# A change to a kernel

A Trainium2 kernel in raw Bass. Each change is traced through the code before it is run; then its result is given, and at the end why.

## The inputs

From the reference program:

~~~python
D_MODEL = 1024
BATCH = 1
SEQ = 256
DEPTH = 2
GRID_W = 64
CTX_LEN = 256
HEAD_DIM = 64
A_HEADS = (D_MODEL // HEAD_DIM) // 2
A_KV_HEADS = 2
A_WIDTH = A_HEADS * HEAD_DIM
B_HEADS = (D_MODEL // HEAD_DIM) // 2
B_WIDTH = B_HEADS * HEAD_DIM
DECAY_LORA = 64
ICLR_LORA = 64
GATE_LORA = 128
C_HEADS = D_MODEL // HEAD_DIM
C_KV_HEADS = 4
C_WIDTH = C_HEADS * HEAD_DIM
WINDOW = 128
Q_BLOCK = 128
D_FF = 2816
N_MOD = 9
ROPE_THETA = 10000.0
EPS = 1e-6
GN_EPS = 64e-5
NEG_BIG = -1e30
A_COLS = A_WIDTH + 2 * A_KV_HEADS * HEAD_DIM
A_SPLITS = (A_WIDTH, A_WIDTH + A_KV_HEADS * HEAD_DIM)
RWKV_COLS = 3 * B_WIDTH + 2 * DECAY_LORA + 2 * ICLR_LORA + GATE_LORA
RWKV_SPLITS = (B_WIDTH, 2 * B_WIDTH, 3 * B_WIDTH, 3 * B_WIDTH + 2 * DECAY_LORA,
               3 * B_WIDTH + 2 * DECAY_LORA + 2 * ICLR_LORA)
EVEN_COLS = A_COLS + RWKV_COLS
ODD_COLS = C_WIDTH + 2 * C_KV_HEADS * HEAD_DIM
ODD_SPLITS = (C_WIDTH, C_WIDTH + C_KV_HEADS * HEAD_DIM)
ATTN_QBLOCK = 128
def setup_inputs(seed=0):
    out = dict(first_inputs(seed))
    for name, value in second_inputs(seed + 1).items():
        if name != "x":
            out[name + "_2"] = value
    return out
def setup_inputs(seed=0):
    import zlib
    import numpy as np
    out = dict(_drawn_inputs(seed))
    spreads = {}
    factors = {'q_gain': 8.0,
     'k_gain': 8.0,
     'rwkv_w2': 4.206,
     'rwkv_k_k': 6.811,
     'rwkv_k_a': 4.948,
     'rwkv_gn_w': 8.0,
     'rwkv_gn_b': 8.0,
     'sink': 8.0,
     'l0_norm_2': 5.519,
     'l0_b_mod_2': 3.897,
     'l0_mla_q_norm_2': 8.0,
     'l0_mla_w_uq_2': 4.408,
     'l0_mla_kv_norm_2': 8.0,
     'l0_mlstm_conv_b_2': 64.0,
     'l0_mlstm_b_i_2': 63.922,
     'l0_mlstm_norm_2': 6.803,
     'l1_norm_2': 3.949,
     'l1_b_mod_2': 4.035,
     'l1_gla_norm_2': 8.0,
     'l1_na_rpb_2': 8.0}
    for name, (base, spread) in spreads.items():
        noise = np.random.default_rng([zlib.crc32(name.encode()), seed]).standard_normal(out[name].shape)
        drawn = base * np.exp(spread * noise) if base else spread * noise
        out[name] = __import__('jax').numpy.asarray(drawn.astype(out[name].dtype))
    for name, factor in factors.items():
        out[name] = (out[name] * factor).astype(out[name].dtype)
    return out
~~~

## The kernel

This version passes the check below. Parts that the changes do not touch are left out, as marked.

~~~python
from contextlib import ExitStack
import numpy as np
import concourse.bass as bass
from concourse import mybir
F32 = mybir.dt.float32
F32R = mybir.dt.float32r
I32 = mybir.dt.int32
ALU = mybir.AluOpType
ACT = mybir.ActivationFunctionType
AX = mybir.AxisListType
P = 128
D = 1024
KT = D // P
TC = 256
T = 2 * TC
TT = T // P
DFF = 2816
FT = DFF // P
GRID_W = 64
HD = 64
EPS, GN_EPS = 1e-6, 64e-5
NEG = -1e30
DECAY_C = float(np.exp(-0.5))
RING = 4
# ... lines 25 to 48 left out
LN_EXP = "natural_log_exp_and_others"
# ... lines 50 to 68 left out
DONE_AT, _ = offsets(MULTIPLIED)
SPLIT_AT, _ = offsets([(stage, n) for stage, (_, n) in DONE_AT.items()
# ... lines 71 to 74 left out
FIRST_AT, _ = offsets([(stage, gpsimd_splits(stage)) for stage in FIRST_SPLITS])
VECTOR_SPLIT_AT, _ = offsets([(stage, n - gpsimd_splits(stage)) for stage, (_, n) in SPLIT_AT.items()])
EARLY = -1
NORMS = [(ALL, 0, KT, 2, 0), (ALL, 3 * KT, 4 * KT, 2, 1), (ALL, 6 * KT, 7 * KT, 4, 2),
         (ALL, 72, 72 + KT, 2, 3), (ALL, 72 + 3 * KT, 72 + 4 * KT, 2, 4), (LAT, 72 + 6 * KT, 72 + 7 * KT, 4, 5),
         (ALL, 144, 144 + KT, 2, 7), (ALL, 168, 168 + KT, 4, 8)]
GAIN_NORMS = [("fgain", 0, 6), ("fn", 4, 9)]
# ... lines 82 to 111 left out
    return sum(len(attention_pairs(which)) for which in ATTENTIONS[:a])
def build(nc, xin, ctx2, condrows, stream_k, stream_f, vecs, consts, tables, small, nabias, out):
    VO, NV = offsets(VECS)
    CO, NCST = offsets(CONSTS)
    TO, _ = offsets(TABLES)
    SO, NS = offsets(SMALL)
    with ExitStack() as ctx:
# ... lines 119 to 130 left out
        BIG = sb("projections", [P, 30, T])
        WORK = sb("work", [P, 28, T])
# ... lines 133 to 137 left out
        MODS = sb("modulation", [P, 192, 2])
# ... lines 139 to 143 left out
        epsb = sb("epsilons", [P, 4])
        banks = ctx.enter_context(nc.psum_tensor("bank", [P, 8, 512], F32))
        pb = [banks[:, i, :] for i in range(8)]
        EXTRA = sb("extra_tiles", [P, 4, T])
# ... lines 148 to 151 left out
        def V(name, i=0, n=1):
            return vec[:, VO[name][0] + i:VO[name][0] + i + n]
        def C(name, i=0, n=None):
            o, w = CO[name]
            return cst[:, o + i:o + i + (w if n is None else n)]
        def TAB(name, i=0, n=None):
            first = {"cosme": "cosme", "sinme": "cosme", "cosmo": "cosme", "sinmo": "cosme", "cosmk": "cosme",
                     "sinmk": "cosme", "ident64": "reset"}.get(name, name)
            o, w = TO[name][0] - TO[first][0] + 3 * T, TO[name][1]
            return SPARE[:, :, :].rearrange("p a t -> p (a t)")[:, o + i:o + i + (w if n is None else n)]
# ... lines 162 to 182 left out
        slab_done = sem("slab_multiplied")
# ... lines 184 to 191 left out
        tables_loaded = sem("tables_loaded")
# ... lines 193 to 206 left out
        heads_ready = sem("heads_ready")
        values_ready = sem("values_by_token_ready")
# ... lines 209 to 218 left out
        def take(pe, n, i=None, per=0):
            full = 16 * (n // RING + 1)
            pe.wait_ge(slot_full[n % RING], full if i is None else i * (16 * per // RING) + full)
            return ring[:, n % RING, :]
# ... lines 223 to 298 left out
        def mod_place(dve, lo, i=None):
            o = VO["bmod0"][0] + lo
            at = slice(lo, lo + 4) if i is None else bass.ds(i * 4 + lo, 4)
            bias = vec[:, o:o + 4] if i is None else vec[:, bass.ds(i * 4 + o, 4)]
# ... lines 303 to 378 left out
        def norm_scalar(act, n, stage, x_ready=None, x0=0):
            cols, shift, scale, bank, place = NORMS[n]
# ... lines 381 to 393 left out
            for kt in range(KT):
                act.wait_ge(scaled, place * KT + kt + 1)
                if kt % 2:
                    for s, p, q in segments(cols):
                        act.activation(NORMED[:, kt, p:q], NORMED[:, kt, p:q], ACT.Identity,
                                       bias=MODS[:, shift + kt, s:s + 1])
                    act.drain()
                    act.activation(H_HI[:, kt, a:b], NORMED[:, kt, a:b], ACT.Copy).then_inc(modulated, 1)
                else:
                    for s, p, q in segments(cols):
                        ins = act.activation(H_HI[:, kt, p:q], NORMED[:, kt, p:q], ACT.Identity,
                                             bias=MODS[:, shift + kt, s:s + 1])
# ... lines 406 to 426 left out
        def norm_vector(dve, n, stage):
            cols, shift, scale, bank, place = NORMS[n]
# ... lines 429 to 456 left out
        def gain_norm_scalar(act, g, x_ready, x0):
            _, bank, place = GAIN_NORMS[g]
# ... lines 459 to 462 left out
        def gain_norm_vector(dve, g):
            gain, bank, place = GAIN_NORMS[g]
# ... lines 465 to 471 left out
        def linear_copied(p, m):
            who = linear_copier(p, m)
            return copied[who], linear_copies_before(p, who) + sum(linear_copier(p, k) == who for k in range(m + 1))
        def linear_tensor(pe, p, between=None, beside=None):
            stage, n, norm = LINEARS[p]
            def product(m, i, cols):
                a, b = cols
                c = VECTOR_SPLIT_AT[stage][0] + m
                pe.wait_ge(split_ready, c if i is None else i * 4 + c)
                if linear_bank(p, m) == 7:
                    if m > 4:
                        pe.wait_ge(q_rotated, m - 4)
                else:
                    c = linear_copies_before(p, m % 2) - 2 + m // 2 + 1
                    pe.wait_ge(copied[m % 2], c if i is None else i * 2 + c)
                for kt in range(KT):
                    mm = split_product(pe, pb[linear_bank(p, m)][:, a:b], EARLY if m == 2 else m, kt, H_HI[:, kt, a:b], H_LO[:, kt, a:b],
                                       kt == 0, kt == KT - 1)
                mm.then_inc(slab_done, 1)
            for who in range(2):
                pe.wait_ge(copied[who], linear_copies_before(p, who) - 1)
            first_products(pe, stage, norm, LINEAR_RUNS[p][0][1])
            run = 0
            for r, (steps, cols) in enumerate(LINEAR_RUNS[p]):
                m = max(run, 2)
                while m < run + steps and m < 4:
                    product(m, None, cols)
                    if beside is not None:
                        next(beside, None)
                    m += 1
                turns = 0 if beside is not None else max(0, run + steps - m) // 4
                if turns:
                    with pe.Fori(0, turns) as i:
                        for k in range(4):
                            product(m + k, i, cols)
                for k in range(m + 4 * turns, run + steps):
                    product(k, None, cols)
                    if beside is not None:
                        next(beside, None)
                run += steps
                if between is not None:
                    between(r)
            if beside is not None:
                for _ in beside:
                    pass
        def linear_steps(eng, p, step, beside=None):
# ... lines 518 to 540 left out
        def linear_scalar(act, p, beside=None):
            stage, n, _ = LINEARS[p]
            n0, p0 = SLAB_AT[stage][0], DONE_AT[stage][0]
            def step(m, i, cols):
                a, b = cols
                act.wait_ge(slab_done, p0 + m + 1 if i is None else i * 4 + (p0 + m + 1))
                if i is not None or 0 < m < n - 2:
                    split_hi(act, m, n0 + m + 2, D, i, 4)
                if linear_copier(p, m) == 0:
                    act.activation(linear_out(linear_place(p, m), i, a, b), pb[linear_bank(p, m)][:, a:b], ACT.Copy,
                                   scale=linear_scale(p, m)).then_inc(copied[0], 1)
            linear_steps(act, p, step, beside)
        def linear_vector(dve, p, beside=None):
            stage, n, _ = LINEARS[p]
            n0, p0, s0 = SLAB_AT[stage][0], DONE_AT[stage][0], SPLIT_AT[stage][0]
            def step(m, i, cols):
                a, b = cols
                if i is not None or 0 < m < n - 2:
                    split_lo(dve, m, n0 + m + 2, s0 + m + 3 if i is None else i * 4 + (s0 + m + 3))
                if linear_copier(p, m):
                    dve.wait_ge(slab_done, p0 + m + 1 if i is None else i * 4 + (p0 + m + 1))
                    out = linear_out(linear_place(p, m), i, a, b)
                    if linear_scale(p, m) == 1.0:
                        dve.tensor_copy(out, pb[m % 4][:, a:b]).then_inc(copied[1], 1)
                    else:
                        dve.tensor_scalar(out, pb[m % 4][:, a:b], linear_scale(p, m), None, ALU.mult).then_inc(copied[1], 1)
            linear_steps(dve, p, step, beside)
        def all_copied(eng, p, who):
            eng.wait_ge(copied[who], linear_copies_before(p + 1, who))
# ... lines 570 to 576 left out
        def residual_tensor(pe, r):
            stage, (a, b), _ = RESIDUALS[r]
            s0 = VECTOR_SPLIT_AT[stage][0]
            _, OUT_HI, OUT_LO = mixer_output(r)
# ... lines 581 to 591 left out
        def residual_scalar(act, r):
# ... lines 593 to 595 left out
            OUT, OUT_HI, _ = mixer_output(r)
# ... lines 597 to 628 left out
        def ffn_tensor(pe, f):
# ... lines 630 to 648 left out
            with pe.Fori(0, KT // 4) as i:
                for k in range(4):
                    pe.wait_ge(ffn_added, i * 4 + (f * KT + k + 1))
                    t = 0
                    for part, n in enumerate(OUT_PARTS):
# ... lines 654 to 661 left out
                        mm.then_inc(slab_done, 1)
# ... lines 663 to 667 left out
        def ffn_scalar(act, f):
# ... lines 669 to 671 left out
            def turn(i, n, p, t, each, first, last):
                for k in range(4):
                    j = k // 2
                    act.wait_ge(slab_done, counted(i, p + k + 1, 4))
# ... lines 676 to 679 left out
                    if k % 2:
                        act.wait_ge(hidden, counted(i, 2 + f * FT + t + j + 1, 2))
                        act.activation(hidden_tile(t + j, i, a, b), HIDDEN[:, j, a:b], ACT.Copy).then_inc(hidden_hi, 1)
                    else:
                        act.wait_ge(hidden, counted(i, 1 + f * FT + t + j + 1, 2))
                        act.activation(GATE[:, a:b], pb[2 * j][:, a:b], ACT.Silu).then_inc(gated, 1)
# ... lines 686 to 691 left out
            for s in range(2, len(slabs)):
                act.wait_ge(slab_done, p1 + s - 1)
# ... lines 694 to 696 left out
        def ffn_vector(dve, f):
# ... lines 698 to 700 left out
            def turn(i, n, p, t, each, first, last):
                for k in range(4):
                    j = k // 2
                    if k % 2:
                        dve.drain()
                        dve.wait_ge(slab_done, counted(i, p + k + 1, 4))
# ... lines 707 to 726 left out
            for s in range(2, len(slabs) + 2):
# ... lines 728 to 736 left out
                if (s - 1) % len(OUT_PARTS) == 0:
                    kt = (s - 1) // len(OUT_PARTS) - 1
                    dve.wait_ge(slab_done, p1 + s - 1)
# ... lines 740 to 744 left out
        def attention_operands(which, t, b, qt):
# ... lines 746 to 751 left out
            if which == "mla":
                return WORK[:, 2 * t + b, q], (EXTRA if b else WORK[:, 8:12, :])[:, t, :], t * P + HD * b
# ... lines 754 to 772 left out
        def attend_tensor(pe, a):
            which, u0 = ATTENTIONS[a], pairs_before(a)
            pairs = attention_pairs(which)
            n = len(pairs)
            pe.wait_ge(heads_ready, a + 1)
# ... lines 778 to 783 stand in the diff
                    nk = len(key_tiles(which, qt)) * P
                    if it >= 2:
                        pe.wait_ge(probs_ready, u0 + it - 1)
                    for b in range(2):
                        q, k, _ = attention_operands(which, t, b, qt)
# ... lines 789 to 791 left out
                if 0 <= u < n:
# ... lines 793 to 795 left out
                    for b in range(2):
                        for i in range(len(key_tiles(which, pairs[u][1]))):
                            mm = pe.transpose(pb[4 + b][:, tok(i)], attention_probs(which, u)[:, b, tok(i)], C("ident"))
# ... lines 799 to 814 left out
                yield
        def attend_vector(dve, a):
# ... lines 817 to 819 left out
            if which == "odd":
                dve.wait_ge(tables_loaded, 16 * 2)
            if which == "na":
                dve.wait_ge(nab_loaded, 16)
            for it in range(n + 4):
                if it < n:
# ... lines 826 to 833 left out
                    if which == "na":
                        bias = WORK[:, 0:8, :].rearrange("p a (b k) -> p (a b) k", k=TC)[:, 2 * it:2 * it + 2, :]
# ... lines 836 to 873 left out
        def attend_scalar(act, a):
# ... lines 875 to 877 left out
            for it in range(n + 4):
                u = it - 4
                if 0 <= u < n and which == "odd":
                    t, qt = pairs[u]
                    act.wait_ge(mixed, u0 + u + 1)
                    act.activation(BIG[:, t, qt * P:qt * P + P], pb[6][:, 0:P], ACT.Copy).then_inc(mixed_copied, 1)
                    if qt == 3:
                        act.drain()
                        act.activation(mixer_output(1)[1][:, t, TC:T], BIG[:, t, TC:T], ACT.Copy).then_inc(mixer_hi, 1)
                if it < n:
# ... lines 888 to 893 left out
                    if which == "odd":
                        first = 0 if qt == 3 else 1
                        act.activation(st[:, 2 + first:4, :], st[:, first:2, :], ACT.Exp)
                    for b in range(2):
                        ins = act.activation(attention_probs(which, it)[:, b, 0:nk], pb[2 * (it % 2) + b][:, 0:nk], ACT.Exp,
                                             bias=st[:, 0, b:b + 1], accum_out=st[:, 4, b:b + 1])
# ... lines 900 to 908 left out
        qk_squared, qk_summed, qk_rooted = sem("head_or_rank_squared"), sem("head_or_rank_squares_summed"), sem("head_or_rank_rms_ready")
        qk_normed, qk_turned = sem("head_or_rank_normed"), sem("head_rotated_half_ready")
        values_turned = sem("values_transposed")
        q_turned, q_rotated, k_turned = sem("query_half_ready"), sem("queries_rotated"), sem("key_half_ready")
        RANKS = 5
        rope_spread = sem("mla_key_positions_spread")
        q_copied, k_copied, v_copied = sem("mla_query_copied"), sem("mla_key_copied"), sem("mla_value_copied")
        mq_turned, mq_rotated, mk_turned = sem("mla_query_half_ready"), sem("mla_queries_rotated"), sem("mla_key_half_ready")
        def rotate(dve, jobs, scale, scratch, turned, late=False):
            for i, (x, bank, cos, sin) in enumerate(jobs):
                tmp = scratch[:, i, :]
                dve.scalar_tensor_tensor(out=tmp[:, 0:TC], in0=x[:, TC:T], scalar=scale, in1=cos, op0=ALU.mult,
                                         op1=ALU.mult)
                dve.wait_ge(turned, i + 1)
                dve.scalar_tensor_tensor(out=tmp[:, TC:T], in0=bank[:, TC:T], scalar=scale, in1=sin, op0=ALU.mult,
                                         op1=ALU.mult)
            dve.drain()
            for i, (x, _, _, _) in enumerate(jobs):
                if late:
                    dve.tensor_tensor(x[:, TC:TC + P], scratch[:, i, P:TC], scratch[:, i, TC + P:T], ALU.add)
                else:
                    dve.tensor_tensor(x[:, TC:T], scratch[:, i, 0:TC], scratch[:, i, TC:T], ALU.add)
        def turn_values(pe, src, n, bank0):
            for tt in range(TT):
                for j in range(n):
                    mm = pe.transpose(pb[bank0 + tt][:, j * P:(j + 1) * P], src[:, j, tt * P:(tt + 1) * P], C("ident"))
            return mm
        def even_heads_scalar(act):
# ... lines 937 to 940 left out
            for i in range(5):
                act.wait_ge(qk_summed, i + 1)
                act.activation(WORK[:, 20 + i, :], pb[i][:, :], ACT.Ln, bias=epsb[:, 1:2] if i < 4 else epsb[:, 0:1],
                               scale=1.0 if i < 4 else 1.0 / HD)
            act.drain()
            for i in range(5):
                act.activation(pb[i][:, :], WORK[:, 20 + i, :], ACT.Exp, scale=-0.5).then_inc(qk_rooted, 1)
            act.wait_ge(values_turned, 1)
            act.activation(BIG[:, 28, :], pb[5][:, :], ACT.Copy).then_inc(values_ready, 1)
            for n in range(2):
                wkv_decays_scalar(act, n)
        def even_heads_tensor(pe):
# ... lines 953 to 955 left out
            for i in range(5):
                pe.wait_ge(qk_squared, i + 1)
                pe.matmul(pb[i][:, :], C("blk"), WORK[:, 20 + i, :], start=True, stop=True).then_inc(qk_summed, 1)
            for tt in range(TT):
                mm = pe.transpose(pb[5][:, tt * P:(tt + 1) * P], BIG[:, EVEN_Q + 5, tt * P:(tt + 1) * P], C("ident"))
            mm.then_inc(values_turned, 1)
            for i in range(5):
                pe.wait_ge(qk_normed, i + 1)
                pe.matmul(pb[i][:, TC:T], C("rot"), BIG[:, EVEN_Q + i, TC:T], start=True, stop=True).then_inc(qk_turned, 1)
        def even_heads_vector(dve):
            dve.wait_ge(tables_loaded, 16)
            for n in range(2):
                wkv_decay_sums(dve, n)
            for i in range(5):
                q = BIG[:, EVEN_Q + i, :]
                dve.wait_ge(qk_rooted, i + 1)
                dve.scalar_tensor_tensor(out=q, in0=q, scalar=V("qgain" if i < 4 else "kgain"), in1=pb[i][:, :],
                                         op0=ALU.mult, op1=ALU.mult).then_inc(qk_normed, 1)
# ... lines 974 to 976 left out
            dve.drain().then_inc(heads_ready, 1)
        def odd_beside_tensor(pe):
# ... lines 979 to 981 left out
            for s in range(8):
                if s:
                    next(attention)
                else:
                    for m in range(4):
                        pe.wait_ge(*linear_copied(1, m))
# ... lines 988 to 994 left out
                    mm.then_inc(values_turned, 1)
                pe.wait_ge(*linear_copied(1, 4 + s))
                pe.matmul(pb[7][:, 0:TC], C("rot"), BIG[:, s, TC:T], start=True, stop=True).then_inc(q_turned, 1)
# ... lines 998 to 1002 left out
        def odd_beside_vector(dve):
            attention = attend_vector(dve, 1)
            def rotate_key(i):
                x, tmp = BIG[:, 8 + i, :], BIG[:, 26 + i, :]
                dve.wait_ge(*linear_copied(1, i))
# ... lines 1008 to 1014 left out
            def rotate_query(s):
                x, tmp = BIG[:, s, TC:T], BIG[:, 25 + s % 2, :]
                dve.wait_ge(*linear_copied(1, 4 + s))
                dve.scalar_tensor_tensor(out=tmp[:, 0:TC], in0=x, scalar=HD ** -0.5, in1=C("cosa"), op0=ALU.mult,
                                         op1=ALU.mult)
                dve.wait_ge(q_turned, s + 1)
                dve.scalar_tensor_tensor(out=tmp[:, TC:T], in0=pb[7][:, 0:TC], scalar=HD ** -0.5, in1=C("sina"),
                                         op0=ALU.mult, op1=ALU.mult)
                dve.drain()
                dve.tensor_tensor(x, tmp[:, 0:TC], tmp[:, TC:T], ALU.add).then_inc(q_rotated, 1)
            for _ in range(3):
                yield
            for s in range(8):
                if s:
                    next(attention)
                else:
                    for i in range(2):
                        rotate_key(i)
                    dve.drain().then_inc(heads_ready, 1)
# ... lines 1034 to 1036 left out
                yield
            yield from attention
        def odd_beside_scalar(act):
            attention = attend_scalar(act, 1)
            for _ in range(3):
                yield
            for s in range(8):
                if s:
                    next(attention)
                    next(attention)
                else:
                    act.wait_ge(values_turned, 2)
                    act.activation(BIG[:, 20:22, 0:TC], tiles(pb[5][:, :], TC), ACT.Copy)
                    act.activation(BIG[:, 23, 0:TC], pb[6][:, 0:TC], ACT.Copy).then_inc(values_ready, 1)
                yield
# ... lines 1052 to 1141 stand in the diff
        def na_heads_tensor(pe):
            all_copied(pe, 3, 0)
            all_copied(pe, 3, 1)
            turn_values(pe, BIG[:, 16:20, :], 4, 0).then_inc(values_turned, 1)
            pe.wait_ge(spans_used, 2)
            turn_values(pe, BIG[:, 4:8, :], 4, 4).then_inc(gv_turned, 1)
        def na_heads_scalar(act):
            act.wait_ge(values_turned, 4)
            for tt in range(TT):
                ins = act.activation(WORK[:, 12 + tt, :], pb[tt][:, :], ACT.Copy)
            ins.then_inc(values_ready, 1)
        def na_heads_vector(dve):
            all_copied(dve, 3, 0)
            dve.drain().then_inc(heads_ready, 1)
            dve.wait_ge(gv_turned, 1)
            for tt in range(TT):
# ... lines 1158 to 1235 left out
        def wkv_ahead_scalar(act):
# ... lines 1237 to 1248 left out
            for j in range(4):
                act.activation(WORK[:, 8 + j, :], WORK[:, 8 + j, :], ACT.Exp, scale=-0.5).then_inc(kk_rooted, 1)
# ... lines 1251 to 1660 left out
        def wkv_readout_scalar(act):
# ... lines 1662 to 1669 left out
            for j in range(4):
                act.activation(WORK[:, j, :], WORK[:, j, :], ACT.Exp, scale=-0.5).then_inc(y_rooted, 1)
# ... lines 1672 to 1694 left out
        gates_ready, out_gated = sem("readout_gates_ready"), sem("readout_heads_gated")
        MV = BIG[:, 0:5, :].rearrange("p a t -> p (a t)")[:, 0:TT * 4 * 130].rearrange("p (s h c) -> p s h c", h=4, c=130)
        BY_TOKEN = WORK[:, 0:4, :]
        ROWS = 64
        IGR, LFR, BCR, MMR, TMP1 = (SPARE[0:ROWS, i, :] for i in (0, 1, 2, 6, 7))
        AR, RBR = IGR, BCR
        CONV = WORK[:, 8:16, :]
        ACOL, EMCOL = (WORK[:, 10, i * TT * ROWS:(i + 1) * TT * ROWS].rearrange("p (t r) -> p t r", r=ROWS) for i in range(2))
# ... lines 1703 to 1706 left out
        conv_ready, conv_silu = sem("convolution_ready"), sem("convolution_silu")
        mv_turned, mv_ready = sem("mlstm_values_transposed"), sem("mlstm_values_ready_from_scalar")
        mv_ready_vector, selectors_ready = sem("mlstm_values_ready_from_vector"), sem("mlstm_row_selectors_ready")
        gates_summed, gates_biased, gates_logged = sem("mlstm_gates_gathered"), sem("mlstm_gates_biased"), sem("mlstm_gates_logged")
# ... lines 1711 to 1732 left out
        def convolution_gpsimd(pool):
# ... lines 1734 to 1738 left out
            pool.drain().then_inc(conv_ready, 1)
        def spread_positions_gpsimd(pool):
            pool.wait_ge(heads_ready, 3)
            for t in range(4):
                pool.tensor_copy(EXTRA[0:HD, t, :], BIG[0:HD, 29, :]).then_inc(rope_spread, 1)
        def stabiliser_vector(dve):
            dve.wait_ge(gates_biased, 1)
            dve.tensor_scalar(LFR, pb[5][0:ROWS, :], vec[0:ROWS, VO["bf"][0]:VO["bf"][0] + 1], 0.0, ALU.add, ALU.min)\
# ... lines 1747 to 1769 left out
        def gates_scalar(act):
            act.wait_ge(gates_summed, 1)
            act.activation(IGR, pb[4][0:ROWS, :], ACT.Identity, bias=vec[0:ROWS, VO["bi"][0]:VO["bi"][0] + 1])
            act.activation(TMP1, pb[5][0:ROWS, :], ACT.Abs, bias=vec[0:ROWS, VO["bf"][0]:VO["bf"][0] + 1])\
               .then_inc(gates_biased, 1)
            act.drain()
# ... lines 1776 to 1792 stand in the diff
            for d in range(2):
                ins = dve.tensor_copy(SELROW[:, 4 * d:4 * d + 4, :], along(C("ident", 32 * d, 4)[0:ROWS, :], P))
            ins.then_inc(selectors_ready, 1)
            dve.memset(MV[:, :, :, P:P + 1], 1.0)
            dve.wait_ge(mv_turned, 1)
# ... lines 1798 to 1800 left out
            def mask_diagonal(u):
                dve.wait_ge(rows_spread, u + 1)
                dve.tensor_tensor(tiles(RD), tiles(pb[0][:, :]), over(C("nu" if UNITS[u][0] == 0 else "nl"), TT), ALU.add)\
                   .then_inc(rd_ready, 1)
            def weigh(u):
# ... lines 1806 to 1808 left out
                for si in range(TT):
# ... lines 1810 to 1847 left out
        def mlstm_scalar(act):
# ... lines 1849 to 1856 left out
            def copy_head(h):
                act.wait_ge(head_turned, h + 1)
                act.activation(H[:, 4 + h, :], pb[1][:, :], ACT.Copy).then_inc(head_copied, 1)
            for u in range(len(UNITS)):
# ... lines 1861 to 1865 left out
                for si in range(TT):
                    s = slice(si * P, (si + 1) * P)
                    ins = act.activation(WGT[u % 2][:, si, s], RD[:, s], ACT.Exp, bias=ACOL[:, si, row:row + 1])
                    for a, b in later_runs(d, si):
                        ins = act.activation(WGT[u % 2][:, si, a * P:b * P], pb[0][:, a * P:b * P], ACT.Exp,
                                             bias=ACOL[:, si, row:row + 1])
# ... lines 1872 to 1936 left out
        def readout_scalar(act, k):
# ... lines 1938 to 1946 left out
            for h in range(4):
                act.wait_ge(out_summed, 4 * k + h + 1)
                act.activation(WORK[:, h, a:b], pb[h][:, a:b], ACT.Ln, bias=epsb[:, 0:1] if o0 is None else epsb[:, 3:4],
                               scale=1.0 / P)
# ... lines 1951 to 2139 left out
        def gla_scalar(act):
            def far(g):
# ... lines 2142 to 2145 left out
                act.activation(CTXA2[g % 2], banks[:, 4:6, :], ACT.Copy).then_inc(far_ready, 1)
# ... lines 2147 to 2194 left out
        def _(pe):
# ... lines 2196 to 2201 left out
            linear_tensor(pe, 0, lambda r: wkv_ahead_tensor(pe, r))
# ... lines 2203 to 2210 left out
            norm_tensor(pe, 3)
            ffn_tensor(pe, 2)
            norm_tensor(pe, 4)
            linear_tensor(pe, 1, beside=odd_beside_tensor(pe))
            residual_tensor(pe, 1)
            norm_tensor(pe, 5)
# ... lines 2217 to 2223 stand in the diff
            mlstm_tensor(pe)
            readout_tensor(pe, 0)
            residual_tensor(pe, 2)
            norm_tensor(pe, 7)
            linear_tensor(pe, 3, lambda r: gla_gates_tensor(pe) if r == 1 else None)
            na_heads_tensor(pe)
# ... lines 2230 to 2236 left out
        def _(dve):
# ... lines 2238 to 2243 left out
            linear_vector(dve, 0, wkv_ahead_vector(dve))
# ... lines 2245 to 2252 left out
            norm_vector(dve, 3, "ffn_in2")
            ffn_vector(dve, 2)
            norm_vector(dve, 4, "odd_in")
            linear_vector(dve, 1, odd_beside_vector(dve))
            residual_vector(dve, 1)
            norm_vector(dve, 5, "ffn_in3")
# ... lines 2259 to 2265 stand in the diff
            mlstm_vector(dve)
            readout_vector(dve, 0)
            residual_vector(dve, 2)
            norm_vector(dve, 7, "l1_in")
            linear_vector(dve, 3, gla_ahead_vector(dve))
# ... lines 2271 to 2278 left out
        def _(act):
# ... lines 2280 to 2284 left out
            linear_scalar(act, 0, wkv_ahead_scalar(act))
# ... lines 2286 to 2295 left out
            norm_scalar(act, 4, "odd_in", ffn_added, 4 + 2 * KT + 1)
            linear_scalar(act, 1, odd_beside_scalar(act))
            residual_scalar(act, 1)
            norm_scalar(act, 5, "ffn_in3", mixer_added, 4 + KT + 1)
            ffn_scalar(act, 3)
# ... lines 2301 to 2307 stand in the diff
            mlstm_scalar(act)
            readout_scalar(act, 0)
            residual_scalar(act, 2)
            norm_scalar(act, 7, "l1_in", mixer_added, 4 + 2 * KT + 1)
            linear_scalar(act, 3, gla_ahead_scalar(act))
# ... lines 2313 to 2319 left out
        def load_table(pool, first, last, stage):
            a, b = TO[first][0], sum(TO[last])
            pool.wait_ge(slab_done, sum(DONE_AT[stage]))
            pool.dma_start(SPARE[:, :, :].rearrange("p a t -> p (a t)")[:, 3 * T:3 * T + b - a], tables[:, a:b])\
                .then_inc(tables_loaded, 16)
        @block.gpsimd
        def _(pool):
            pool.wait_ge(slab_done, 12)
            pool.dma_start(EXTRA[:, :, :], condrows[:, 0, :]).then_inc(cond_loaded, 16)
            first_splits_gpsimd(pool, "ffn_in0")
            norm_gpsimd(pool, 0)
            pool.wait_ge(slab_done, FIRST_MODS + 2)
# ... lines 2332 to 2342 left out
            pool.dma_start(EXTRA[:, :, :], condrows[:, 0, :]).then_inc(cond_loaded, 16)
# ... lines 2344 to 2350 left out
            pool.dma_start(EXTRA[:, :, :], condrows[:, 1, :]).then_inc(cond_loaded, 16)
# ... lines 2352 to 2354 left out
            pool.dma_start(ODD_MASK, tables[:, TO["wmask"][0]:sum(TO["wmask"])]).then_inc(tables_loaded, 16)
# ... lines 2356 to 2375 left out
        def _(sp):
# ... lines 2377 to 2403 left out
            for stage, count in SLABS:
                n = SLAB_AT[stage][0]
                first, looped = min(count, RING if n == 0 else 2 * RING), count
# ... lines 2407 to 2432 left out
def shape_constants():
# ... lines 2434 to 2438 left out
    rotm = np.zeros((P, P))
# ... lines 2440 to 2443 left out
    sel_i, sel_f = np.zeros((P, 64)), np.zeros((P, 64))
# ... lines 2445 to 2476 left out
def lay_out(a):
# ... lines 2478 to 2480 left out
    slabs_k, slabs_f = [], []
# ... lines 2482 to 2489 left out
    def ffn(f, w_in, w_out):
# ... lines 2491 to 2495 left out
        else:
            slabs.append(w_in[2:])
        slabs_k.extend(slabs)
        slabs_f.append(w_out.reshape(FT, P, KT, P).transpose(2, 1, 0, 3).reshape(KT, P, DFF))
# ... lines 2500 to 2504 left out
    slabs_k.append(units[:MOD_BATCHES[0][1]])
# ... lines 2506 to 2519 left out
    square(padded(a["l0_w_in_2"], np.concatenate([c[0:640], c[672:2720], c[2736:3760], krope, gates, none(16), krope,
                                                  none(32)])))
    uq = np.zeros((4, P, D), np.float32)
    for h in range(8):
        q = np.arange(96 * h, 96 * h + 96)
# ... lines 2525 to 2533 stand in the diff
                                                  c[1056:3616]])))
    square(a["l1_w_out_2"])
    col = lambda v: np.asarray(v).reshape(-1, P).T
    def gate_rows(v):
        out = np.zeros((P, 1), np.float32)
# ... lines 2539 to 2541 left out
    v = {"c": pair(a["c"][0], a["c_ctx"]), "bmod0": col(a["b_mod"][0]), "bmod1": col(a["b_mod"][1]),
# ... lines 2543 to 2547 left out
         "bm0": col(a["l0_b_mod_2"]), "qn": col(a["l0_mla_q_norm_2"]), "kvn": col(a["l0_mla_kv_norm_2"]),
# ... lines 2549 to 2560 left out
    bias = a["l1_na_rpb_2"][:, k // GRID_W - q // GRID_W + 7, np.clip(k % GRID_W - q % GRID_W + 15, 0, 30)]
    start = np.clip(q % GRID_W - 8, 0, GRID_W - 16)
    inside = (k % GRID_W >= start) & (k % GRID_W < start + 16)
    bias = np.where(inside, bias, np.float32(NEG))
    bias = np.stack([bias[2 * t + b, (qt - 2) * P:(qt - 1) * P] for t, qt in attention_pairs("na") for b in range(2)], 1)
# ... lines 2566 to 2572 left out
def kernel(**inputs):
# ... lines 2574 to 2578 left out
    for name in INPUTS:
        arrays[name] = np.ascontiguousarray(laid[name])
        args.append(nc.dram_tensor(name, arrays[name].shape, F32, kind="ExternalInput").ap())
# ... lines 2582 to 2585 left out
~~~

## The check

Each version is built for the chip and then run in the instruction-level simulator with its race detector on. The run must end, and the outputs must be finite and agree with the reference within bounds. A version can fail by a data race, a semaphore race, a deadlock, NaN or inf, wrong values, a read of memory that it has not written, or a refusal by the build. The simulator fills memory that was never written with NaN and refuses most reads of bytes that still belong to an earlier tile. The race detector takes semaphore waits and drains, with what follows from them, as order. Queue order serves between TensorE's matmuls and transposes, except in the row-tile case below; on another engine it does not order a compute instruction's write after an earlier compute instruction's read, whatever the distance. It also counts as data races, when nothing orders them, two engines on one PSUM bank and 32-partition quadrant, reads included; two matmuls from different row tiles of one tiling mode into one bank and quadrant; and two Pool instructions in which different Q7 cores both read or both write the same 16 partitions, the cores being counted from each operand's start partition. A wait on an engine's compute instruction covers its earlier compute instructions. Most reads of SBUF or PSUM bytes last written under another tensor's name are refused, padding included.

## Change 1, to the kernel above

~~~diff
--- before.py
+++ after.py
@@ -778,6 +778,7 @@
             pe.wait_ge(values_ready, a + 1)
             if which == "mla":
                 pe.wait_ge(rope_spread, 8)
+                pe.wait_ge(mq_rotated, 8)
             for it in range(n + 3):
                 if it < n:
                     t, qt = pairs[it]
@@ -1052,90 +1053,129 @@
             yield from attention
             act.drain().then_inc(mixer_ready, KT)
         UP0, UPD = SLAB_AT["mla_up"][0], DONE_AT["mla_up"][0]
-        def mla_heads_scalar(act):
-            act.preload_act_table_set(LN_EXP)
-            all_copied(act, 2, 1)
-            act.drain()
+        def mla_ahead_scalar(act):
+            for _ in range(4):
+                yield
             for i in range(5):
+                act.wait_ge(*linear_copied(2, i))
                 act.activation(WORK[:, i, :], BIG[:, i, :], ACT.Square).then_inc(qk_squared, 1)
+            yield
+            yield
             for i, n in enumerate((3, 2)):
                 act.wait_ge(qk_summed, RANKS + i + 1)
-                act.activation(WORK[:, 5 + i, :], pb[i][:, :], ACT.Ln, bias=epsb[:, 0:1], scale=1.0 / (n * P))
+                act.activation(WORK[:, 5 + i, :], pb[4 + i][:, :], ACT.Ln, bias=epsb[:, 0:1], scale=1.0 / (n * P))
                 act.drain()
                 act.activation(pb[6 + i][:, :], WORK[:, 5 + i, :], ACT.Exp, scale=-0.5).then_inc(qk_rooted, 1)
-            gates_scalar(act)
-            silus_scalar(act)
-            act.wait_ge(qk_normed, RANKS + 5)
-            for h in range(8):
-                act.wait_ge(slab_done, UPD + h // 2 + 1)
-                act.activation(WORK[:, h, :], pb[h][:, :], ACT.Copy, scale=96 ** -0.5).then_inc(q_copied, 1)
-            act.wait_ge(slab_done, UPD + 5)
-            for t in range(4):
-                act.activation(WORK[0:HD, 8 + t, :], pb[t][0:HD, :], ACT.Copy)
-                act.activation(EXTRA[HD:P, t, :], pb[t][HD:P, :], ACT.Copy).then_inc(k_copied, 1)
-            act.wait_ge(values_turned, 3)
-            for tt in range(TT):
-                ins = act.activation(WORK[:, 12 + tt, :], pb[4 + tt][:, :], ACT.Copy)
-            ins.then_inc(values_ready, 1)
-            act.wait_ge(heads_ready, 3)
-            for t in range(4):
-                act.activation(WORK[HD:P, 8 + t, :], BIG[HD:P, 29, :], ACT.Copy).then_inc(rope_spread, 1)
-        def mla_heads_tensor(pe):
-            all_copied(pe, 2, 0)
-            all_copied(pe, 2, 1)
-            pe.matmul(pb[4][0:ROWS, :], C("sel_i"), BIG[:, 29, :], start=True, stop=True)
-            pe.matmul(pb[5][0:ROWS, :], C("sel_f"), BIG[:, 29, :], start=True, stop=True).then_inc(gates_summed, 1)
+            yield
+            act.preload_act_table(ACT.Silu)
+            for _ in range(13):
+                yield
+            act.wait_ge(conv_ready, 1)
+            for i in range(8):
+                act.activation(BIG[:, 5 + i, :], CONV[:, i, :], ACT.Silu).then_inc(conv_silu, 1)
+                if i % 4 == 3:
+                    yield
+            for h in range(4):
+                act.wait_ge(*linear_copied(2, 17 + h))
+                act.activation(BIG[:, 17 + h, :], BIG[:, 17 + h, :], ACT.Tanh, scale=0.5)
+                if h % 2:
+                    yield
+            for i in range(KT):
+                act.wait_ge(*linear_copied(2, 21 + i))
+                ins = act.activation(BIG[:, 21 + i, :], BIG[:, 21 + i, :], ACT.Silu)
+                if i == KT - 1:
+                    ins.then_inc(gates_ready, 1)
+                if i % 2:
+                    yield
+            act.preload_act_table_set(LN_EXP)
+        def mla_ahead_tensor(pe):
+            for _ in range(4):
+                yield
             for i in range(5):
-                bank, first, last = (0, 0, 2) if i < 3 else (1, 3, 4)
+                bank, first, last = (4, 0, 2) if i < 3 else (5, 3, 4)
                 pe.wait_ge(qk_squared, RANKS + i + 1)
                 mm = pe.matmul(pb[bank][:, :], V("ones", 0, P), WORK[:, i, :], start=i == first, stop=i == last)
                 if i == last:
                     mm.then_inc(qk_summed, 1)
-            pe.wait_ge(qk_normed, RANKS + 3)
-            pe.wait_ge(qk_rooted, RANKS + 2)
-            for n in range(4):
+            yield
+        def mla_ahead_vector(dve):
+            for _ in range(7):
+                yield
+            for i in range(5):
+                dve.wait_ge(qk_rooted, RANKS + i // 3 + 1)
+                dve.scalar_tensor_tensor(out=BIG[:, i, :], in0=BIG[:, i, :], scalar=V("qn", i) if i < 3 else V("kvn", i - 3),
+                                         in1=pb[6 + i // 3][:, :], op0=ALU.mult, op1=ALU.mult).then_inc(qk_normed, 1)
+                if i % 2:
+                    yield
+        def mla_heads_scalar(act):
+            gates_scalar(act)
+            act.wait_ge(heads_ready, 3)
+            for t in range(4):
+                act.activation(WORK[HD:P, 8 + t, :], BIG[HD:P, 29, :], ACT.Copy).then_inc(rope_spread, 1)
+            act.wait_ge(slab_done, UPD + 1)
+            for t in range(4):
+                act.activation(WORK[0:HD, 8 + t, :], pb[t][0:HD, :], ACT.Copy)
+                act.activation(EXTRA[HD:P, t, :], pb[t][HD:P, :], ACT.Copy).then_inc(k_copied, 1)
+            for h in range(8):
+                act.wait_ge(slab_done, UPD + 2 + h // 2 + 1)
+                act.activation(WORK[:, h, :], pb[h][:, :], ACT.Copy, scale=96 ** -0.5).then_inc(q_copied, 1)
+                if h == 1:
+                    act.wait_ge(values_turned, 3)
+                    for tt in range(TT):
+                        ins = act.activation(WORK[:, 12 + tt, :], pb[4 + tt][:, :], ACT.Copy)
+                    ins.then_inc(values_ready, 1)
+        def mla_heads_tensor(pe):
+            all_copied(pe, 2, 0)
+            all_copied(pe, 2, 1)
+            pe.wait_ge(qk_normed, RANKS + 5)
+            pe.matmul(pb[4][0:ROWS, :], C("sel_i"), BIG[:, 29, :], start=True, stop=True)
+            pe.matmul(pb[5][0:ROWS, :], C("sel_f"), BIG[:, 29, :], start=True, stop=True).then_inc(gates_summed, 1)
+            pe.matmul(pb[6][:, TC:T], C("rotm"), BIG[:, 29, TC:T], start=True, stop=True).then_inc(mk_turned, 1)
+            for n in range(2):
                 w = take(pe, UP0 + n)
-                if n == 2:
+                if n == 1:
                     pe.wait_ge(gates_biased, 1)
                     pe.wait_ge(forgets_read, 1)
-                if n == 3:
-                    pe.wait_ge(qk_normed, RANKS + 5)
+                    pe.wait_ge(heads_ready, 3)
+                for t in range(4):
+                    for i in range(2):
+                        mm = pe.matmul(pb[4 * n + t][:, :], w[:, (2 * t + i) * P:(2 * t + i + 1) * P], BIG[:, 3 + i, :],
+                                       start=i == 0, stop=i == 1)
+                mm.then_inc(slab_done, 1)
+            for n in range(4):
+                w = take(pe, UP0 + 2 + n)
+                if n < 2:
+                    pe.wait_ge(k_copied, 2 * n + 2)
+                if n == 2:
+                    pe.wait_ge(values_ready, 3)
                 for j in range(2):
                     for i in range(3):
                         mm = pe.matmul(pb[2 * n + j][:, :], w[:, (3 * j + i) * P:(3 * j + i + 1) * P], BIG[:, i, :],
                                        start=i == 0, stop=i == 2)
                 mm.then_inc(slab_done, 1)
-            for n in range(2):
-                w = take(pe, UP0 + 4 + n)
-                pe.wait_ge(q_copied, 4 * n + 4)
-                for t in range(4):
-                    for i in range(2):
-                        mm = pe.matmul(pb[4 * n + t][:, :], w[:, (2 * t + i) * P:(2 * t + i + 1) * P], BIG[:, 3 + i, :],
-                                       start=i == 0, stop=i == 1)
-                mm.then_inc(slab_done, 1)
-            for h in range(8):
-                pe.wait_ge(*((k_copied, h + 1) if h < 4 else (v_copied, h - 3)))
-                pe.matmul(pb[h][:, TC:T], C("rotm"), WORK[:, h, TC:T], start=True, stop=True).then_inc(mq_turned, 1)
-            pe.wait_ge(mq_rotated, 1)
-            pe.matmul(pb[0][:, TC:T], C("rotm"), BIG[:, 29, TC:T], start=True, stop=True).then_inc(mk_turned, 1)
-            turn_values(pe, WORK[:, 16:20, :], 4, 4).then_inc(values_turned, 1)
+                if n == 0:
+                    pe.wait_ge(v_copied, 4)
+                    turn_values(pe, WORK[:, 16:20, :], 4, 4).then_inc(values_turned, 1)
+                for h in range(2 * n - 2 if n else 0, 2 * n + 2 if n == 3 else 2 * n):
+                    pe.wait_ge(q_copied, h + 1)
+                    pe.matmul(pb[h][:, TC:T], C("rotm"), WORK[:, h, TC:T], start=True, stop=True).then_inc(mq_turned, 1)
         def mla_heads_vector(dve):
-            for i in range(5):
-                dve.wait_ge(qk_rooted, RANKS + i // 3 + 1)
-                dve.scalar_tensor_tensor(out=BIG[:, i, :], in0=BIG[:, i, :], scalar=V("qn", i) if i < 3 else V("kvn", i - 3),
-                                         in1=pb[6 + i // 3][:, :], op0=ALU.mult, op1=ALU.mult).then_inc(qk_normed, 1)
+            all_copied(dve, 2, 1)
+            dve.wait_ge(tables_loaded, 16 * 3)
+            rotate(dve, [(BIG[:, 29, :], pb[6], TAB("cosmk"), TAB("sinmk"))], 1.0, WORK[:, 27:28, :], mk_turned)
+            dve.drain().then_inc(heads_ready, 1)
             stabiliser_vector(dve)
-            dve.wait_ge(slab_done, UPD + 6)
+            dve.wait_ge(slab_done, UPD + 2)
             for t in range(4):
                 dve.tensor_copy(WORK[:, 16 + t, :], pb[4 + t][:, :]).then_inc(v_copied, 1)
-            dve.wait_ge(q_copied, 8)
-            dve.wait_ge(tables_loaded, 16 * 3)
-            rotate(dve, [(WORK[:, h, :], pb[h], TAB("cosmo" if h % 2 else "cosme"),
-                          TAB("sinmo" if h % 2 else "sinme"))
-                         for h in range(8)], 1.0, WORK[:, 20:28, :], mq_turned)
-            dve.drain().then_inc(mq_rotated, 1)
-            rotate(dve, [(BIG[:, 29, :], pb[0], TAB("cosmk"), TAB("sinmk"))], 1.0, WORK[:, 20:21, :], mk_turned)
-            dve.drain().then_inc(heads_ready, 1)
+            for h in range(8):
+                x, tmp = WORK[:, h, :], WORK[:, 20 + h, :]
+                dve.wait_ge(q_copied, h + 1)
+                dve.tensor_tensor(tmp[:, 0:TC], x[:, TC:T], TAB("cosmo" if h % 2 else "cosme"), ALU.mult)
+                dve.wait_ge(mq_turned, h + 1)
+                dve.tensor_tensor(tmp[:, TC:T], pb[h][:, TC:T], TAB("sinmo" if h % 2 else "sinme"), ALU.mult)
+                dve.drain()
+                dve.tensor_tensor(x[:, TC:T], tmp[:, 0:TC], tmp[:, TC:T], ALU.add).then_inc(mq_rotated, 1)
         def na_heads_gpsimd(pool):
             pool.wait_ge(slab_done, DONE_AT["l1_in"][0] + 4)
             pool.dma_start(WORK[:, 0:8, :].rearrange("p a b -> p (a b)"), nabias).then_inc(nab_loaded, 16)
@@ -1776,17 +1816,6 @@
             act.activation(TMP1, TMP1, ACT.Exp, scale=-1.0)
             act.drain()
             act.activation(TMP1, TMP1, ACT.Ln, bias=1.0).then_inc(gates_logged, 1)
-        def silus_scalar(act):
-            act.preload_act_table(ACT.Silu)
-            act.wait_ge(conv_ready, 1)
-            for i in range(8):
-                act.activation(BIG[:, 5 + i, :], CONV[:, i, :], ACT.Silu).then_inc(conv_silu, 1)
-            for h in range(4):
-                act.activation(BIG[:, 17 + h, :], BIG[:, 17 + h, :], ACT.Tanh, scale=0.5)
-            for i in range(KT):
-                ins = act.activation(BIG[:, 21 + i, :], BIG[:, 21 + i, :], ACT.Silu)
-            ins.then_inc(gates_ready, 1)
-            act.preload_act_table_set(LN_EXP)
         def out_places(b):
             return banks[:, 6:8, :].rearrange("p b (t c) -> p b t c", c=TC)[:, :, :, b]
         def mlstm_vector(dve):
@@ -2217,7 +2246,7 @@
             ffn_tensor(pe, 3)
             gain_norm_tensor(pe, 0)
             norm_tensor(pe, 6)
-            linear_tensor(pe, 2)
+            linear_tensor(pe, 2, beside=mla_ahead_tensor(pe))
             mla_heads_tensor(pe)
             for _ in attend_tensor(pe, 2):
                 pass
@@ -2259,7 +2288,7 @@
             ffn_vector(dve, 3)
             gain_norm_vector(dve, 0)
             norm_vector(dve, 6, "l0_in")
-            linear_vector(dve, 2)
+            linear_vector(dve, 2, mla_ahead_vector(dve))
             mla_heads_vector(dve)
             for _ in attend_vector(dve, 2):
                 pass
@@ -2301,7 +2330,7 @@
             gain_norm_scalar(act, 0, ffn_added, 4 + 3 * KT + 1)
             act.wait_ge(ctx2_loaded, 16)
             norm_scalar(act, 6, "l0_in", scaled, GAIN_NORMS[0][2] * KT + 1)
-            linear_scalar(act, 2)
+            linear_scalar(act, 2, mla_ahead_scalar(act))
             mla_heads_scalar(act)
             for _ in attend_scalar(act, 2):
                 pass
@@ -2525,9 +2554,9 @@
         cols = np.concatenate([q, none(32)] if h % 2 == 0 else [q[64:], none(32), q[:64]])
         w = padded(a["l0_mla_w_uq_2"], cols).reshape(3, P, P).transpose(1, 0, 2).reshape(P, 3 * P)
         uq[h // 2, :, h % 2 * 3 * P:(h % 2 + 1) * 3 * P] = w
-    slabs_k.append(uq)
     ukv = a["l0_mla_w_ukv_2"].reshape(2, P, 4, 2, 2, HD)
     slabs_k.append(ukv.transpose(4, 1, 2, 0, 3, 5).reshape(2, P, D))
+    slabs_k.append(uq)
     square(a["l0_w_out_2"])
     c = np.arange(a["l1_w_in_2"].shape[1])
     square(padded(a["l1_w_in_2"], np.concatenate([c[1024:1040], none(16), c[1040:1056], none(80), c[0:1024],
~~~

### Trace

1. Hunks in order.
 - `attend_tensor`: an added wait, `mq_rotated` 8.
 - MLA block: rank norms and silus become generators run beside linear 2 (WORK 0..6, banks 4..7, BIG 0..4, 5..12, 17..28). Keys and values are multiplied before queries. Rope key turns in bank 6 with scratch WORK 27. Queries are rotated one head at a time.
 - `silus_scalar` removed.
 - Three `linear_*(2)` calls gain a `beside`.
 - `lay_out`: `ukv` is appended before `uq`.

2. Slab order. `take(pe, UP0 + n)` for n = 0, 1 now reads the two `ukv` slabs, and `take(pe, UP0 + 2 + n)` the four `uq` slabs. The stage total stays 6 and `slab_done` rises UPD+1..UPD+6 in PE order. Keys wait UPD+1, values UPD+2, head h waits `UPD + 2 + h // 2 + 1`: h=0 gives UPD+3, h=7 gives UPD+6. All agree with the layout.

3. Rank norms beside the linear. PE yields four times; its first `next` follows product 2, so the sums run after product 6. ACT squares BIG 0..4 after its own four yields, waiting `linear_copied(2, i)`, i up to 4. `linear_steps` is left out, so its first `next` could follow step 0 or 1: squares then follow step 4 or 5. Copy 4 is ACT's own even copy and already issued either way. PE needs `qk_squared` 6..10; product 6 needs only the splits of slab 6 (step 4) and the copy of 2. ACT's Ln comes two nexts later, DVE's scaling at its eighth. No cycle appears.

4. Banks for that part. Sums go to 4 and 5; ACT writes rms to 6 and 7; linear 2 copies on DVE from `pb[m % 4]`, and the PE wait spaces reuse by four products, so 0..3 belong to the linear. ACT reads 4 after `qk_summed` 6 while PE may write 5, another bank. DVE reads 6 and 7 after `qk_rooted` 6 and 7. Later PE waits `qk_normed, RANKS + 5` before reusing any of 4..7.

5. Do WORK 0..4 still hold norm scratch? Their buffers are partly left out. The squares wait for copies up to 4, hence for product 4 with its complete H. The existing NA bias DMA takes WORK 0:8 at `DONE_AT["l1_in"][0] + 4`, which shows how that region is used. PE reads WORK 0..4 before `qk_summed`, and the query copies come much later. Nothing printed contradicts it.

6. Can ACT's `conv_ready` wait block the linear? Yields before it: 4, 2, 1, 13, total 20, so it falls at the 21st next, step 20 or 21. The Pool convolution needs BIG 5..12, copied by then; its own waits (lines 1734 to 1738) are left out. If they named all copies of linear 2, ACT would hang; the printed lines do not say so. Tanh and silu groups then take nexts 23 to 28. The last waits `linear_copied(2, 28)`, ACT's own even copy: at step 28 if nexts start at step 1. Under a start at step 0 it would be step 27 and hang. The odd generator has 3 + 8 turns for 12 steps, which matches eleven nexts from step 1 and s falling at step 4+s on PE too. The printed counts favour the safe reading, without proving it.

7. Silu overwrites BIG 5..12 after `conv_ready`, which follows a Pool drain. Tanh and silu in place wait for their tile's copy. ACT later writes WORK 8..15 where it read CONV itself: a write after a read on one engine. `gates_scalar` has `act.drain()` between, so it is ordered.

8. Removed waits: `all_copied(act, 2, 1)` is replaced by per-tile waits. DVE now writes WORK 27 early. Might Pool convolution scratch or H lie there? DVE's copy of 29 follows PE's last product, whose split needed ACT's step 27, beyond the `conv_ready` wait. Both possible earlier users are ordered before it.

9. Rope key. PE reads BIG 29 for sel_i, sel_f, then rotm into bank 6, incrementing `mk_turned`. `rotate` waits 1, drains, then writes BIG 29 TC:T; PE matmuls complete in issue order, so the earlier reads are over. `heads_ready` 3 follows a drain; Pool and ACT spread after it, giving `rope_spread` 8 in disjoint partition halves. `tables_loaded` 48 is still needed before `heads_ready` 3. The third load's stage is left out; were it mla_up, PE would hang at n=1, but nothing printed says that. It already had to precede the Pool spread on its queue.

10. Keys and values. kv n=0 writes banks 0..3 after both `all_copied`. n=1 writes 4..7 after `gates_biased`, `forgets_read`, `heads_ready` 3 (frees 6), with 7 freed by `qk_normed` 10. DVE sends `heads_ready` before `stabiliser_vector`; ACT's `gates_scalar` comes before its wait. No loop.

11. Queries.
 - n=0: `k_copied` 2 frees 0, 1; then `v_copied` 4 and transposes into 4..7.
 - n=1: `k_copied` 4 frees 2, 3; then h=0, 1 rotate on `q_copied` 1, 2.
 - n=2: `values_ready` 3 frees 4..7; h = 2, 3.
 - n=3: h = 4..7.
 ACT copies h=0, 1 at UPD+3, values after `values_turned` 3, then h=2 at UPD+4. PE reaches the transposes before needing any query copy, so ACT's wait is met. `mq_turned` ends at 8.

12. DVE rotation for h: reads x after `q_copied` h+1, reads `pb[h][:, TC:T]` after `mq_turned` h+1, drains, adds into x; PE's read of x precedes `mq_turned`. Scratch WORK 27 at h=7 was read by the key rotation; drains lie between. Operands share start partitions, with at most one from PSUM. Attention waits `mq_rotated` 8, covering x and banks 0..7, and `probs` writes follow from PE scores.

13. Tables: Ln and Exp run under the set that norm 6 uses, silu is preloaded, LN_EXP is restored at the end.

14. Forecast: the riskiest new point is ACT waiting for `conv_ready` and `linear_copied(2, 28)` inside a linear it helps to copy. The yield counts place them at steps 21 and 28, after what they need; the residual risk is a hang in the left-out lines. The new bank reuses are each closed by a named wait, so a pass is expected.

Verdict before the run: it passes the check (chance of passing: 76 in 100).

### Result

The version passed the check. It also gave the right result on a Trainium2 chip.

## Why change 1 passed

A near version failed with a data race:

~~~text
RaceCondition: Single-core race (core 0)
READ(projections) without proper synchronization with prior op WRITE(projections) which is DVE instruction #2150, but this READ is only synchronized with DVE instructions through #2148.
Prior Instruction I-14025 : DVE TensorCopy wait:S[slab_multiplied]>=367 out=[dt.float32@projections_set+14848:[[15360, 128], [1, 512]]] in=[dt.float32@bank_set+512:[[4096, 128], [1, 512]]]  update:S[tile_copied_by_vector]++1
[cut]
~~~

From that version to this one:

~~~diff
--- before.py
+++ after.py
@@ -1084,7 +1084,8 @@
                 act.wait_ge(*linear_copied(2, 21 + i))
                 ins = act.activation(BIG[:, 21 + i, :], BIG[:, 21 + i, :], ACT.Silu)
+                if i == KT - 1:
+                    ins.then_inc(gates_ready, 1)
                 if i % 2:
                     yield
-            ins.then_inc(gates_ready, 1)
             act.preload_act_table_set(LN_EXP)
         def mla_ahead_tensor(pe):
@@ -1160,4 +1161,5 @@
                     pe.matmul(pb[h][:, TC:T], C("rotm"), WORK[:, h, TC:T], start=True, stop=True).then_inc(mq_turned, 1)
         def mla_heads_vector(dve):
+            all_copied(dve, 2, 1)
             dve.wait_ge(tables_loaded, 16 * 3)
             rotate(dve, [(BIG[:, 29, :], pb[6], TAB("cosmk"), TAB("sinmk"))], 1.0, WORK[:, 27:28, :], mk_turned)
~~~

The easiest place to break is DVE's first use of the rope key. DVE itself copies tile 29 out of its bank, and the new order makes `rotate(dve, [(BIG[:, 29, :], pb[6], ...` its first work after linear 2. The first instruction in `rotate` reads `x[:, TC:T]` before `dve.wait_ge(turned, i + 1)`, so `mk_turned` does not order that read. `all_copied(dve, 2, 1)` does, because it waits for all of DVE's linear-2 copies.

The near version lacks that line. Its message names a write at `projections_set+14848`, and 14848 / 512 = 29. The source is `bank_set+512`, bank 1 = 29 % 4, and the copy increments `tile_copied_by_vector`. The reader is cut off; it is likely the first `scalar_tensor_tensor` of `rotate`, since PE's reads follow its own `all_copied` waits. The read was covered only through #2148, and the write is #2150.

The rule comes from the message and a skill page. DVE queue order does not make a read after a write safe, and the Trainium skill on VectorE reports stale data on trn2 for such pairs.

In the kernel before the change, the key rotation came after `dve.drain().then_inc(mq_rotated, 1)`. The move of `gates_ready` does not touch tile 29.

The trace in hindsight. The decisive read was not traced: step 9 covers PE's reads of BIG 29 and DVE's later write, but not DVE's first read of a tile it had just copied. Steps 8 and 10 mention DVE's copy of 29 and "both `all_copied`", yet the wait in `mla_heads_vector` is never cited. The bank and slab recounts in steps 2 and 11 hold. In step 6, 20 yields precede the `conv_ready` wait, and the last group falls at the 28th next. The pass settles the hang doubts of steps 3, 6 and 9 and the scratch doubts of steps 5 and 8, which rested on left-out lines. Step 13's table set also did.

To carry over. When work is moved to directly behind a loop in which the same VectorE writes its input, check that a semaphore wait covering the last write, or an explicit drain after that write, precedes the first read, including reads that come before the helper's own wait.
